# Neural trunk with RWKV time mixing, gated feed-forward and spatial gating

A Trainium2 kernel in Tile, and a series of changes to it. Each change is traced through the code, then its result is given.

The kernel keeps 512 tokens of width 1024 as four `[128, 1024]` tiles, and `rwkv` walks `PLAN` over four batches of two feature tiles each. Per batch it projects, forms decay and key terms, inverts small triangular blocks, builds chunk operators `MV`, scans eight chunks of 64 tokens, and ends with group norm, bonus and gate. TensorE forms most large products as three F32R products of hi and lo parts in PSUM tiles of one bank each, ScalarE and VectorE empty the banks, and DRAM tiles such as `Vd`, `Td` and `od` carry data between steps. Semaphores come from the order in which accesses are traced. Every SBUF or PSUM tile takes a slot of its tag at its first write and, when all of them are held, waits until an earlier tile of that tag has had its last access.

## The inputs

The reference program's inputs, by name, type and shape:

~~~text
x: float32 [1, 512, 1024]
norm_gains: float32 [2, 4, 1024]
rwkv_mix: float32 [1, 6, 1024]
rwkv_w_rkv: float32 [1, 3, 1024, 1024]
rwkv_w0: float32 [1, 1024]
rwkv_w1: float32 [1, 1024, 64]
rwkv_w2: float32 [1, 64, 1024]
rwkv_a0: float32 [1, 1024]
rwkv_a1: float32 [1, 1024, 64]
rwkv_a2: float32 [1, 64, 1024]
rwkv_g1: float32 [1, 1024, 160]
rwkv_g2: float32 [1, 160, 1024]
rwkv_k_k: float32 [1, 1024]
rwkv_k_a: float32 [1, 1024]
rwkv_r_k: float32 [1, 16, 64]
rwkv_gn_w: float32 [1, 1024]
rwkv_gn_b: float32 [1, 1024]
rwkv_w_o: float32 [1, 1024, 1024]
sgu_w_in: float32 [1, 1024, 2048]
sgu_b_in: float32 [1, 2048]
sgu_ln_w: float32 [1, 1024]
sgu_ln_b: float32 [1, 1024]
sgu_ws: float32 [1, 8, 128, 128]
sgu_bs: float32 [1, 8, 128]
sgu_w_out: float32 [1, 1024, 1024]
ffn_w_gate: float32 [2, 1024, 2816]
ffn_w_up: float32 [2, 1024, 2816]
ffn_w_down: float32 [2, 2816, 1024]
~~~

## The kernel

This version passes the check below. Parts that the changes do not touch are left out, as marked.

~~~python
from contextlib import ExitStack
import concourse.bass as bass
import concourse.tile as tile
from concourse import mybir
from concourse.masks import make_identity
F32 = mybir.dt.float32
F32R = mybir.dt.float32r
I32 = mybir.dt.int32
AF = mybir.ActivationFunctionType
ALU = mybir.AluOpType
P = 128
T = 512
D = 1024
KT = D // P
TT = T // P
H2 = 8
C = 64
NC = T // C
DFF = 2816
NJ = DFF // P
RMS_EPS = 1e-6
GN_EPS = 64e-5
LN_EPS = 1e-5
LN_HALF = -0.6931471805599453
BANKS_RWKV = dict(pa=(0,), pl=(1, 2), pt=(3, 4), pb=(5, 6), pe=(0, 7, 3, 4), us=(0,), yp=(7,), mp=(5,), pf=(6,),
                  h0=(1, 3, 5, 7), h1=(2, 4, 0, 6), tr=(1, 2))
BANKS = dict(pa=(3, 4, 0, 7), pb=(1, 2, 5, 6), h0=(1, 2, 5, 6), h1=(3, 4, 0, 7), tr=(1, 2, 5, 6))
SLOTS = 17
E2 = 7
PLAN = "P0 E0 P1 P2 E1 P3 I0 E2 E3 X0 O0 V0 O1 V1 S0 I1 O2 V2 S1 N0 V3 O3 S2 N1 N2 S3 N3".split()
XV = "xxeeesss"
XSLOTS = 13
LAG = 2
DECAY = 0.5 * 0.6065306597126334
class Norm:
    def __init__(self, trunk, col):
        self.k, self.col = trunk, col
        self.hT, self.xts, self.y = [], [], []
    def step(self, tt, xt):
        k, nc = self.k, self.k.nc
# ... lines 41 to 51 left out
    def finish(self):
        k = self.k
        junk = k.sm.tile([P, D], F32, name="hn", tag="hn", bufs=2)
        for xt in self.xts:
            s = [k.sumsq(xt[:, c:c + 512], junk[:, c:c + 512]) for c in (0, 512)]
            y = k.sm.tile([P, 1], F32, name="y2", tag="y2", bufs=8)
            self.y.append(k.rsqrt1(s[1], k.part(s[0], 1.0 / D, RMS_EPS), 1.0 / D, y))
    def row(self):
        k, nc = self.k, self.k.nc
        t = k.sm.tile([P, D], F32, name="hn", tag="hn", bufs=2)
        yb, dg = t[:, 0:T], t[:, T:2 * T]
        pt = k.bank("tr", "yb")
        for tt in range(TT):
            nc.gpsimd.tensor_scalar(dg[:, tt * P:(tt + 1) * P], k.ident, self.y[tt][:, 0:1], None, op0=ALU.mult)
        nc.tensor.matmul(pt, k.ones, dg, start=True, stop=True)
        nc.scalar.copy(yb, pt)
        return yb
class Trunk:
    def __init__(self, ctx, tc, ins, out):
# ... lines 71 to 75 left out
        self.const = ep(tc.tile_pool(name="const", bufs=1))
        self.wp = ep(tc.tile_pool(name="wp", bufs=2))
        self.xp = ep(tc.tile_pool(name="xp", bufs=TT))
        self.f0p = ep(tc.tile_pool(name="f0p", bufs=2))
        self.gp = ep(tc.tile_pool(name="gp", bufs=2))
        self.sm = ep(tc.tile_pool(name="sm", bufs=4))
        self.sp = ep(tc.tile_pool(name="sp", bufs=1))
        self.wx, self.nw = None, 0
        self.side = nc.vector
        self.ps = ep(tc.tile_pool(name="ps", bufs=1, space=bass.MemoryType.PSUM))
        self.tags, self.turn = BANKS_RWKV, {}
        self.ident = self.const.tile([P, P], F32, name="ident")
        make_identity(nc, self.ident)
        self.ones = self.const.tile([P, P], F32, name="ones")
        nc.gpsimd.memset(self.ones, 1.0)
        nc.scalar.activation(self.small("rr"), self.ones[:, 0:1], AF.Sqrt)
    def bank(self, tag, name):
        use = self.tags[tag]
        n = self.turn.get(use, 0)
        self.turn[use] = n + 1
        return self.ps.tile([P, 512], F32, name=name, tag=f"b{use[n % len(use)]}", bufs=1)
    def pa(self, name="pa"):
        return self.bank("pa", name)
    def pb(self, name="pb"):
        return self.bank("pb", name)
    def accs(self, half):
        return [self.bank("h1" if half else "h0", "acc") for _ in range(TT)]
    def slot(self, shape, dt, name, tag="s"):
        if tag == "x":
            return self.sx.tile(shape, dt, name=name, tag="x", bufs=XSLOTS)
        return self.sp.tile(shape, dt, name=name, tag="s", bufs=SLOTS)
    def split(self, hi, lo, src):
        self.nc.scalar.copy(hi, src)
        self.nc.vector.tensor_tensor(lo, src, hi.bitcast(F32), op=ALU.subtract)
    def weight(self, src, pool=False, spare=None):
        nc = self.nc
        shape = [P] + list(src.shape[1:])
        raw = self.wp.tile(shape, F32, name="wraw", tag="wraw", bufs=2)
        nc.sync.dma_start(out=raw, in_=src)
        self.nw += 1
        wp = self.wx if self.wx and self.nw % 2 else self.wp
        if spare:
            hi, lo = (spare(n, shape, F32R) for n in ("whi", "wlo"))
        else:
            hi = wp.tile(shape, F32R, name="whi", tag="whi", bufs=2)
            lo = wp.tile(shape, F32R, name="wlo", tag="wlo", bufs=2)
        if pool:
            nc.scalar.copy(hi, raw)
            nc.gpsimd.tensor_tensor(lo, raw, hi.bitcast(F32), op=ALU.subtract)
        else:
            self.split(hi, lo, raw)
        return hi, lo
    def mm3(self, out, lhs, rhs, start, stop):
        mm = self.nc.tensor.matmul
        mm(out, lhs[0], rhs[0], start=start, stop=False)
        mm(out, lhs[0], rhs[1], start=False, stop=False)
        mm(out, lhs[1], rhs[0], start=False, stop=stop)
    def rsqrt(self, ss, n, scale, eps):
        nc, sm = self.nc, self.sm
        v = nc.vector
        a = sm.tile([P, n], F32, name="nr_a", tag="nr_a")
        v.tensor_scalar(a, ss, scale, eps, op0=ALU.mult, op1=ALU.add)
        h = sm.tile([P, n], I32, name="nr_h", tag="nr_h")
        v.tensor_scalar(h, a.bitcast(I32), 1, None, op0=ALU.arith_shift_right)
        y = sm.tile([P, n], F32, name="nr_y", tag="nr_y")
        v.tensor_scalar(y.bitcast(I32), h, -1.0, float(0x5F3759DF), op0=ALU.mult, op1=ALU.add)
        t = sm.tile([P, n], F32, name="nr_t", tag="nr_t")
# ... lines 143 to 147 left out
    def bcast_row(self, row):
        t = self.gp.tile([P, D], F32, name="gain", tag="gain", bufs=2)
        self.nc.gpsimd.dma_start(out=t, in_=row.partition_broadcast(P))
        return t
    def small(self, name):
        return self.sm.tile([P, 1], F32, name=name, tag=name, bufs=6 if name in ("rc", "rh") else 4)
    def sumsq(self, src, junk):
        s = self.small("ss")
        self.nc.scalar.activation(junk, src, AF.Square, accum_out=s)
        return s
    def part(self, s, scale, eps):
        g = self.side
        c, h = self.small("rc"), self.small("rh")
        g.tensor_scalar(c, s, scale, eps, op0=ALU.mult, op1=ALU.add)
        g.tensor_scalar(h, s, -0.5 * scale, -0.5 * eps, op0=ALU.mult, op1=ALU.add)
        return c, h
    def rsqrt1(self, s, part, scale, y=None):
        nc, v = self.nc, self.nc.vector
        c, h = part
        r, m, t = (self.small(n) for n in ("rr", "rm", "rt"))
        y = self.small("ry") if y is None else y
        nc.scalar.activation(r, s, AF.Sqrt, scale=scale, bias=c[:, 0:1])
        self.side.tensor_scalar(m, s, -0.5 * scale, h[:, 0:1], op0=ALU.mult, op1=ALU.add)
        v.reciprocal(r, r)
        v.scalar_tensor_tensor(t, r, m[:, 0:1], r, op0=ALU.mult, op1=ALU.mult)
        v.scalar_tensor_tensor(y, t, 1.5, r, op0=ALU.add, op1=ALU.mult)
        return y
    def rows_T(self, xt, bank):
        for q in range(2):
            pt = bank("ptr")
            for j in range(4):
                kt = q * 4 + j
                self.nc.tensor.transpose(pt[:, j * P:(j + 1) * P], xt[:, kt * P:(kt + 1) * P], self.ident)
            yield [(q * 4 + j, pt[:, j * P:(j + 1) * P]) for j in range(4)]
    def prenorm(self, col):
        return Norm(self, col)
    def start_x(self, xts, norm):
        for tt in range(TT):
            norm.step(tt, xts[tt])
        norm.finish()
    def out_proj(self, acts, wrows, nk, row, xts, store=None, tail=3, norm=None, spare=None):
# ... lines 189 to 195 left out
        def mms(half, k, tt, w):
            tok = slice(tt * P, (tt + 1) * P)
            hi, lo = acts(k)
            self.mm3(accs[half][tt], (hi[:, tok], lo[:, tok]), w, k == 0, k == nk - 1)
        def unit(half, u):
            own = spare if half and u < nu - late[1] else None
            hi, lo = self.weight(wrows(u)[:, :, cols[half]], spare=own)
            return [(2 * u + j, (hi[:, j, :], lo[:, j, :])) for j in range(2)]
        def first(half):
            accs[half] = self.accs(half)
            for u in range(nu - late[half]):
                for k, w in unit(half, u):
                    for tt in range(TT):
                        mms(half, k, tt, w)
        def post0(tt, junk):
            acc = accs[0][tt]
            s = self.sumsq(acc, junk)
            if tt % 2 == 0:
                f0.append(self.f0p.tile([P, 2, 512], F32, name="f0", tag="f0", bufs=2))
            v.tensor_tensor(f0[-1][:, tt % 2, :], acc, gain[:, cols[0]], op=ALU.mult)
            part.append(self.part(s, 1.0 / D, RMS_EPS))
            if tt == (0 if spare else TT - 1):
                nc.scalar.activation(junk[:, 0:1], part[tt][0], AF.Sqrt)
        def post1(tt, hn):
            acc, lo, hi = accs[1][tt], hn[:, 0:512], hn[:, 512:1024]
            s = self.sumsq(acc, lo)
            v.tensor_tensor(hi, acc, gain[:, cols[1]], op=ALU.mult)
            y = self.rsqrt1(s, part[tt], 1.0 / D)
            for f, c in ((f0[tt // 2][:, tt % 2, :], cols[0]), (hi, cols[1])):
                v.scalar_tensor_tensor(xts[tt][:, c], f, y[:, 0:1], xts[tt][:, c], op0=ALU.mult, op1=ALU.add)
                if store is not None and tt == TT - 1:
                    nc.sync.dma_start(out=store[tt * P:(tt + 1) * P, c], in_=xts[tt][:, c])
            if store is not None and tt < TT - 1:
                nc.sync.dma_start(out=store[tt * P:(tt + 1) * P, :], in_=xts[tt])
        hn_tile = lambda: self.sm.tile([P, D], F32, name="hn", tag="hn", bufs=2)
# ... lines 231 to 250 left out
    def ffn(self, li, xts, norm, store=None, nxt=None):
# ... lines 252 to 258 left out
        def products(j, ws, acc, a, b):
            for w, ps in zip(ws, acc):
                for kt in range(KT):
                    self.mm3(ps[:, a:b], (w[0][:, kt, :], w[1][:, kt, :]), (hT[kt][:, 0, a:b], hT[kt][:, 1, a:b]),
                             kt == 0, kt == KT - 1)
        first = []
        for j in range(NJ):
# ... lines 266 to 275 left out
            sg = self.fp.tile([P, T], F32, name="sg", tag="sg", bufs=1)
# ... lines 277 to 285 left out
    def load_features(self):
# ... lines 287 to 294 left out
        for n, group in enumerate(groups):
            size = sum(cnt for _, _, cnt in group)
            rows = self.slot([P, D], F32, "frows")[0:size, 0:P]
            vecT = self.const.tile([P, size], F32, name=f"vecT{n}")
# ... lines 299 to 306 left out
        def turn(n):
            vecT, rows, size = turns[n]
            pt = self.bank("pl", "vt")
            nc.tensor.transpose(pt[:, 0:size], rows, self.ident[0:size, 0:size])
            nc.vector.tensor_copy(vecT, pt[:, 0:size])
        turn(0)
        self.features = lambda: turn(1)
    def rwkv(self, x0, nxt):
# ... lines 315 to 317 left out
        with ExitStack() as ctx:
            ep = ctx.enter_context
            rp = ep(tc.tile_pool(name="rp", bufs=1))
            dp = ep(tc.tile_pool(name="dp", bufs=1, space=bass.MemoryType.DRAM))
            Vd = dp.tile([T, D], F32, name="Vd")
            sa = [dp.tile([P, 2, NC, 2, C], F32, name="sa") for _ in range(4)]
            sb = [dp.tile([P, 2, NC, 2, C], F32, name="sb") for _ in range(4)]
            od = dp.tile([KT, P, T], F32, name="od")
            Td = [dp.tile([P, 16, C], F32, name="Td") for _ in range(4)]
            def e(name, shape=(P, T), dt=F32):
                return rp.tile(list(shape), dt, name=name, tag="e", bufs=2)
            def el(name, shape=(P, T), dt=F32):
                return rp.tile(list(shape), dt, name=name, tag="el", bufs=2)
            def e2(name, shape=(P, 2, T), dt=F32):
                return rp.tile(list(shape), dt, name=name, tag="e2", bufs=E2)
            def s4(name, shape, dt=F32):
                return self.slot(shape, dt, name)
            def xslot(name, shape, dt=F32):
                return self.xp.tile(shape, dt, name=name, tag="x", bufs=TT)
            def gslot(name, shape):
                return self.gp.tile(shape, F32, name=name, tag="gain", bufs=2)
            mk2 = rp.tile([P, 2, C], F32, name="mk2")
# ... lines 340 to 344 left out
            mkl = rp.tile([P, C], F32, name="mkl")
# ... lines 346 to 349 left out
            rmask = rp.tile([P, NC, C], mybir.dt.bfloat16, name="rmask")
            g.memset(rmask, 1.0)
            g.memset(rmask[:, :, 0:1], 0.0)
            bones = rp.tile([P, P], F32, name="bones")
# ... lines 354 to 356 left out
            lnh = rp.tile([P, 1], F32, name="lnh")
            g.memset(lnh, LN_HALF)
            hsel = rp.tile([P, 2], F32, name="hsel")
# ... lines 360 to 362 left out
            id32 = rp.tile([P, 32], F32, name="id32")
# ... lines 364 to 366 left out
            LA = rp.tile([P, 2, 2, NC, 32], F32, name="LA")
            LB = rp.tile([P, 2, 2, NC, 32], F32, name="LB")
            f16 = rp.tile([P, 1], F32, name="f16")
# ... lines 370 to 393 left out
            halfb = rp.tile([P, 2, KT], F32, name="halfb")
            v.tensor_scalar(halfb[:, 0, :], self.vec["rwkv_w0"], 0.5, None, op0=ALU.mult)
            v.tensor_scalar(halfb[:, 1, :], self.vec["rwkv_a0"], -0.5, None, op0=ALU.mult)
            hka = rp.tile([P, 2, KT], F32, name="hka")
            v.tensor_scalar(hka[:, 0, :], self.vec["rwkv_k_a"], -1.0, None, op0=ALU.mult)
            v.tensor_scalar(hka[:, 1, :], self.vec["rwkv_k_a"], -1.0, 2.0, op0=ALU.mult, op1=ALU.add)
            nkk = rp.tile([P, KT], F32, name="nkk")
# ... lines 401 to 403 left out
            omix = rp.tile([P, 48], F32, name="omix")
# ... lines 405 to 408 left out
            def mixed(c, kt):
                t = e("xs")
                if xx:
                    v.scalar_tensor_tensor(t, xx[kt // 2][:, kt % 2, :], mixv(c, kt), hk(kt), op0=ALU.mult, op1=ALU.add)
                    return t
                a.activation(t, hk(kt), AF.Copy, scale=omixv(c, kt))
                v.scalar_tensor_tensor(t, hs(kt), mixv(c, kt), t, op0=ALU.mult, op1=ALU.add)
                return t
            def mixed_split(c, where):
                r = []
                for kt in range(KT):
                    t = mixed(c, kt)
                    new = dict(x=xslot, s=s4, e=e2)[where[kt]]
                    s = new("xsp", [P, 2, T], F32R)
                    self.split(s[:, 0, :], s[:, 1, :], t)
                    r.append(s)
                return r
# ... lines 426 to 445 left out
            hid = rp.tile([P, 2, T], F32R, name="hid", tag="hid", bufs=1)
            self.split(hid[:, 0, :], hid[:, 1, :], hf)
            def feat_proj(w, xs, p):
                acc = self.bank("pl", "proj")
                hi, lo = self.weight(w.rearrange("(kt p) n -> p kt n", p=P)[:, :, p * P:(p + 1) * P])
                for kt in range(KT):
                    self.mm3(acc, (hi[:, kt, :], lo[:, kt, :]), (xs[kt][:, 0, :], xs[kt][:, 1, :]), kt == 0, kt == KT - 1)
                return acc
            def kr_proj(b):
                o = []
                for w, xs, n in ((wrkv[1], xk, "k"), (wrkv[0], xr, "r")):
                    t = e2(n)
                    for q in q2:
                        a.copy(t[:, q, :], feat_proj(w, xs, 2 * b + q))
                    o.append(t)
                return o
            sg = rp.tile([P, 2, T], F32R, name="sg")
            sgb = rp.tile([96, T], F32R, name="sgb")
# ... lines 464 to 511 left out
            def small_split(name, src_fn, b):
                raw = rp.tile([P, 2 * P], F32, name=name, tag="ss_raw", bufs=1)
                src_fn(raw, slice(b * 2 * P, (b + 1) * 2 * P))
                hi = rp.tile([P, 2 * P], F32R, name=name + "h", tag="ss_hi", bufs=2)
                lo = rp.tile([P, 2 * P], F32R, name=name + "l", tag="ss_lo", bufs=2)
                self.split(hi, lo, raw)
                return hi, lo
            def load_wa2(raw, cs):
                nc.sync.dma_start(out=raw[0:64], in_=i["rwkv_w2"][0][:, cs])
                nc.sync.dma_start(out=raw[64:128], in_=i["rwkv_a2"][0][:, cs])
            def load_g2(raw, cs):
                nc.sync.dma_start(out=raw, in_=i["rwkv_g2"][0][0:P, cs])
# ... lines 524 to 526 left out
            def early(b, k, r):
                with tc.high_priority():
                    wh, wl = small_split("wa2", load_wa2, b)
                    pc = rp.tile([P, 2, NC], F32, name="pc", tag="pc", bufs=4)
                    pr = lambda q: 2 * b + q
                    fcs = lambda q: slice(q * P, (q + 1) * P)
                    tw, ta = (self.f0p.tile([P, 2, T], F32, name=n, tag="f0", bufs=2) for n in ("tw", "ta"))
                    for q in q2:
                        acc = self.bank("pe", "w")
                        self.mm3(acc, (wh[0:64, fcs(q)], wl[0:64, fcs(q)]), (hid[0:64, 0, :], hid[0:64, 1, :]), True, True)
                        a.activation(tw[:, q, :], acc, AF.Tanh, scale=0.5, bias=halfb[:, 0, pr(q):pr(q) + 1])
                    for q in q2:
                        acc = self.bank("pe", "a")
                        self.mm3(acc, (wh[64:128, fcs(q)], wl[64:128, fcs(q)]), (hid[64:128, 0, :], hid[64:128, 1, :]), True, True)
                        a.activation(ta[:, q, :], acc, AF.Tanh, scale=-0.5, bias=halfb[:, 1, pr(q):pr(q) + 1])
                    v.tensor_scalar(flat(tw), flat(tw), 1.0, None, op0=ALU.add)
# ... lines 543 to 558 left out
                    for q in q2:
                        a.activation(ri[:, q, :], k[:, q, :], AF.Square, scale=fv("rwkv_k_k", pr(q)))
                        ssp = self.bank("pe", "ssp")
                        mm(ssp, bones, ri[:, q, :], start=True, stop=True)
                        v.tensor_scalar(ri[:, q, :], ssp, 1e-24, None, op0=ALU.max)
                    a.activation(flat(ri), flat(ri), AF.Ln)
# ... lines 565 to 573 left out
                    for q in q2:
                        ll = self.bank("pe", "ll")
                        for c in range(NC):
                            for hd in range(2):
                                mm(ll[head[hd], c * C:(c + 1) * C], kk[head[hd], q, c * C:(c + 1) * C], ma[head[hd], q, c * C:(c + 1) * C],
                                   start=True, stop=True)
                        lv = ll.rearrange("p (c t) -> p c t", t=C)
                        for z in (0, 64):
# ... lines 582 to 585 left out
                    for q in q2:
                        v.scalar_tensor_tensor(ta[:, q, :], r[:, q, :], fv("rwkv_r_k", pr(q)), kp[:, q, :], op0=ALU.mult, op1=ALU.mult)
                        for c in range(NC):
                            tt, par = c // 2, c % 2
                            mm(bps[par * 64:par * 64 + 64, (tt * 2 + q) * 2:(tt * 2 + q) * 2 + 2], ta[:, q, c * C:(c + 1) * C],
                               hsel, start=True, stop=True)
                    BN = rp.tile([P, TT, 2, 2], F32, name="bn", tag="bn", bufs=4)
                    v.tensor_copy(BN.rearrange("p t q h -> p (t q h)"), bps[:, 0:16])
# ... lines 594 to 597 left out
                    for hd in range(2):
                        for n, t in ((hd, kk), (1 - hd, kp)):
                            nc.sync.dma_start(out=sb[b][head[hd], :, :, n, :].rearrange("p q c t -> p (q c) t"), in_=sv(t)[head[hd]])
                    return dict(pc=pc, BN=BN)
            def inverses(n):
                Dm = self.sm.tile([P, 2, 528], F32, name="hn", tag="hn", bufs=2)
                g.memset(full(Dm), 0.0)
                g.memset(Dm.rearrange("p b r -> p (b r)")[:, 0:1024:33], 1.0)
                LX = e2("LX", (P, 2, 528))
# ... lines 607 to 611 left out
                for j in range(15):
                    m = 15 - j
                    tm = rp.tile([P, 2, 64], F32, name="tm", tag="tm", bufs=1)
                    tv = tm[:, :, 0:m * (j + 1)].rearrange("p b (i c) -> p b i c", c=j + 1)
                    v.tensor_tensor(tv, LXd[:, :, j + 1:16, j:j + 1].broadcast_to([P, 2, m, j + 1]),
                                    Dmd[:, :, j:j + 1, 0:j + 1].broadcast_to([P, 2, m, j + 1]), op=ALU.mult)
                    v.tensor_tensor(Dmd[:, :, j + 1:16, 0:j + 1], Dmd[:, :, j + 1:16, 0:j + 1], tv, op=ALU.add)
                Dn = self.sm.tile([P, 32, 32], F32, name="hn", tag="hn", bufs=2)
# ... lines 620 to 624 left out
            def merge(b, LAu, LBu, Dn, Dt):
# ... lines 626 to 630 left out
                for u in range(16):
                    for z, hd, x in quarters:
                        mm(Qp[z:z + 32, u * 32:(u + 1) * 32], LAu[z:z + 32, u, :], Dn[z:z + 32, u, :], start=True, stop=True)
                Qs = el("Qs", (P, 16, 32))
                v.tensor_tensor(Qs, Qp.rearrange("p (u s) -> p u s", s=32), id32.unsqueeze(1).broadcast_to([P, 16, 32]), op=ALU.add)
                Np = self.bank("pt", "Np")
                Tp = self.bank("pt", "Tp")
                for u in range(16):
                    for z in (0, 64):
                        mm(Np[z:z + 32, u * 32:(u + 1) * 32], Dt[z:z + 32, u, :], Qs[z:z + 32, u, :], start=True, stop=True)
                for u in range(16):
                    for z, hd, x in quarters:
                        mm(Tp[z:z + 32, u * 32:(u + 1) * 32], Qs[z:z + 32, u, :], Dt[z:z + 32, u, :], start=True, stop=True)
                Dn2 = el("Dn2", (P, 16, 32))
                for z in (0, 64):
                    a.copy(Dn2[z:z + 32].rearrange("p u s -> p (u s)"), Np[z:z + 32, :])
                for z, hd, x in quarters:
                    (a.copy if x else v.tensor_copy)(Tt[z:z + 32, :, 32 * x:32 * x + 32],
                                                     Tp[z:z + 32, :].rearrange("p (u t) -> p u t", t=32))
                Q2p = self.bank("pt", "Q2p")
                for u in range(16):
                    for z in (0, 64):
                        mm(Q2p[z + 32:z + 64, u * 32:(u + 1) * 32], LBu[z:z + 32, u, :], Dn2[z:z + 32, u, :], start=True, stop=True)
                Q2 = el("Q2", (P, 16, 32))
                a.copy(Q2[32:64].rearrange("p u s -> p (u s)"), Q2p[32:64, :])
                v.tensor_copy(Q2[96:128].rearrange("p u s -> p (u s)"), Q2p[96:128, :])
                T2p = self.bank("pt", "T2p")
                for u in range(16):
                    for z in (0, 64):
                        mm(T2p[z:z + 32, u * 32:(u + 1) * 32], Q2[z + 32:z + 64, u, :], Tt[z + 32:z + 64, u, 32:64], start=True, stop=True)
                for z, cp in ((0, a.copy), (64, v.tensor_copy)):
                    cp(Tt[z:z + 32, :, 32:64], T2p[z:z + 32, :].rearrange("p (u t) -> p u t", t=32))
                nc.sync.dma_start(out=Td[b], in_=Tt)
            def operands(b, o):
                Tt = s4("Tt", [P, 16, C])
                nc.sync.dma_start(out=Tt, in_=Td[b])
                MV = o["MV"] = {}
                idh = [self.ident[h, h] for h in head]
                for hh in range(2):
                    ar, st = (e2(n, (P, 2, 4, 2, C)) for n in ("ar", "st"))
                    for t, src in ((ar, sa), (st, sb)):
                        nc.sync.dma_start(out=t.rearrange("p q c n t -> p q (c n t)"),
                                          in_=src[b][:, :, 4 * hh:4 * hh + 4].rearrange("p q c n t -> p q (c n t)"))
                    for q in q2:
                        mv = MV[hh, q] = s4("MV", [P, 4, 2, 2, C])
                        mts = gslot("MVt", [P, 2, 4, 2, C])
                        mo, mt = mts[:, 0].rearrange("p c x t -> p x c t", x=2), mts[:, 1]
                        W = s4("W", [P, 3, 4, C])
                        R = [self.bank("pl", "R") for _ in range(2)]
                        for cc in range(4):
                            for h in range(2):
                                mm(R[h][:, cc * C:(cc + 1) * C], st[head[h], q, cc].rearrange("p n t -> p (n t)"),
                                   ar[head[h], q, cc, 1, :], start=True, stop=True)
                        for h in range(2):
                            v.tensor_tensor(W[:, 1 + h], R[h][:, 0:4 * C].rearrange("p (c t) -> p c t", t=C),
                                            mk2[:, 1:2, :].broadcast_to([P, 4, C]), op=ALU.mult)
                        A = self.bank("pl", "A").rearrange("p (x c t) -> p x c t", x=2, c=4)
                        for cc in range(4):
                            for h in range(2):
                                mm(A[head[h], 1, cc, :], ar[head[h], q, cc, 0, :], st[head[h], q, cc, 1 - h, :], start=True, stop=True)
                            for h in range(2):
                                mm(A[head[h], 0, cc, :], ar[head[h], q, cc, 0, :], idh[h], start=True, stop=True)
                        v.tensor_tensor(mo[:, 1], A[:, 1], mkl.unsqueeze(1).broadcast_to([P, 4, C]), op=ALU.mult)
                        a.copy(mo[:, 0], A[:, 0])
                        B = self.bank("pl", "bT")
                        for cc in range(4):
                            for h in range(2):
                                mm(B[head[h], cc * C:(cc + 1) * C], st[head[h], q, cc, h, :], idh[h], start=True, stop=True)
                        a.copy(W[:, 0].rearrange("p c t -> p (c t)"), B[:, 0:4 * C])
                        mp = self.bank("mp" if b else "pt", "mp").rearrange("p (c x t) -> p c x t", c=4, x=2)
                        for cc in range(4):
                            for x in range(2):
                                for h in range(2):
                                    mm(mp[head[h], cc, h if x == 0 else 1 - h, :], Tt[head[h], q * NC + 4 * hh + cc, :], mo[head[h], x, cc, :],
                                       start=True, stop=True)
                        a.copy(mt.rearrange("p c x t -> p (c x t)"), mp.rearrange("p c x t -> p (c x t)"))
                        G = [self.bank("pt", "G").rearrange("p (c x t) -> p c x t", c=4, x=2) for _ in range(2)]
                        for cc in range(4):
                            for h in range(2):
                                mm(G[h][:, cc], mt[head[h], cc].rearrange("p x t -> p (x t)"), W[head[h], 0:2 + h:1 + h, cc, :],
                                   start=cc == 0, stop=False)
                            for h in range(2):
                                mm(G[h][head[h], cc, 0, :], idh[h], idh[h], start=False, stop=False)
                            for h in range(2):
                                mm(G[h][head[1 - h], cc, 0, :], st[head[h], q, cc, 1 - h, :], idh[h], start=False, stop=False)
                            for h in range(2):
                                mm(G[h][head[h], cc, 1, :], idh[h], ar[head[h], q, cc, 1, :], start=False, stop=cc == 3)
                        for cc in range(4):
                            for h in range(2):
                                mm(G[h][head[1 - h], cc, 1, :], self.ident[:, head[1 - h]], W[:, 1 + h, cc, :], start=False, stop=cc == 3)
                        for h, cp in ((0, a.copy), (1, v.tensor_copy)):
                            cp(mv[:, :, :, h], G[h])
            def scan(b, o, then=None):
                MV, pc = o["MV"], o["pc"]
                Y = xslot("Y", [P, TT, 2, P])
                def new_su(c):
                    su = rp.tile([P, 2, 2, C], F32, name="su", tag="su", bufs=4)
                    vv = Vd[c * C:(c + 1) * C, 2 * b * P:2 * b * P + 2 * P].rearrange("t (q h v) -> t q h v", q=2, h=2)
                    for hd in range(2):
                        nc.sync.dma_start(out=su[64 * (1 - hd):64 * (1 - hd) + 64, :, hd, :], in_=vv[:, :, hd, :])
                        if c == 0:
                            g.memset(su[64 * hd:64 * hd + 64, :, hd, :], 0.0)
                    return su
                su = new_su(0)
                for c in range(NC):
                    hh, cc = c // 4, c % 4
                    tt, par = c // 2, c % 2
                    if c < NC - 1:
                        nsu = new_su(c + 1)
                        us = self.bank("us", "us")
                        for q in q2:
                            for hd in range(2):
                                rows = slice(64 * hd, 64 * hd + 64)
                                mm(us[rows, q * C:(q + 1) * C], MV[hh, q][:, cc, 0, hd, :], su[:, q, hd, :], start=True, stop=True)
                        v.tensor_tensor(nsu[0:64, :, 0, :], us[0:64, 0:2 * C].rearrange("p (q v) -> p q v", q=2),
                                        pc[0:64, :, c:c + 1].broadcast_to([64, 2, C]), op=ALU.mult)
                        for q in q2:
                            a.activation(nsu[64:128, q, 1, :], us[64:128, q * C:(q + 1) * C], AF.Copy,
                                         scale=pc[64:128, q, c:c + 1])
                    if par == 0:
                        yp = self.bank("yp", "Yp")
                    yr = slice(64 * par, 64 * par + 64)
                    for q in q2:
                        for hd in range(2):
                            yc = slice(q * P + hd * C, q * P + hd * C + C)
                            mm(yp[yr, yc], MV[hh, q][:, cc, 1, hd, :], su[:, q, hd, :], start=True, stop=True)
                    if par == 1:
                        a.copy(Y[:, tt].rearrange("p q f -> p (q f)"), yp[:, 0:2 * P])
                    if c < NC - 1:
                        su = nsu
                    if then and c == NC // 2 - 1:
                        then(Y)
                return Y
            def group_norm(Y, tts):
# ... lines 765 to 768 left out
                mu = self.sm.tile([P, n4], F32, name="mu", tag="mu", bufs=2)
                v.tensor_reduce(mu, y4, axis=mybir.AxisListType.X, op=ALU.add)
                v.tensor_scalar(mu, mu, 1.0 / 64, None, op0=ALU.mult)
                v.tensor_tensor(y4, y4, mu.unsqueeze(2).broadcast_to([P, n4, C]), op=ALU.subtract)
                sq = self.sm.tile([P, n4, C], F32, name="hn", tag="hn", bufs=2)
                a.activation(sq.rearrange("p q v -> p (q v)"), yf, AF.Square)
                va = self.sm.tile([P, n4], F32, name="va", tag="va", bufs=2)
                v.tensor_reduce(va, sq, axis=mybir.AxisListType.X, op=ALU.add)
                rs = self.rsqrt(va, n4, 1.0 / 64, GN_EPS)
                v.tensor_tensor(y4, y4, rs.unsqueeze(2).broadcast_to([P, n4, C]), op=ALU.mult)
            def bonus(b, o):
                fs = slice(b * 2 * P, (b + 1) * 2 * P)
                Vn = self.sm.tile([P, TT, 2, 2, C], F32, name="hn", tag="hn", bufs=2)
                nc.sync.dma_start(out=Vn.rearrange("p t q h v -> p t (q h v)"),
                                  in_=Vd.rearrange("(t p) f -> p t f", p=P)[:, :, fs])
                obs = []
                for q in range(2):
                    v.tensor_tensor(Vn[:, :, q], Vn[:, :, q], o["BN"][:, :, q].unsqueeze(3).broadcast_to([P, TT, 2, C]), op=ALU.mult)
                    vt = self.bank("pf", "vt")
                    for tt in range(TT):
                        nc.tensor.transpose(vt[:, tt * P:(tt + 1) * P], Vn[:, tt, q].rearrange("p h v -> p (h v)"), self.ident)
                    ob = (el if b == 3 else e)("ob")
                    a.activation(ob, vt, AF.Identity, bias=fv("rwkv_gn_b", 2 * b + q))
                    obs.append(ob)
                return obs
            def gate_weights(b):
                fs = slice(b * 2 * P, (b + 1) * 2 * P)
                gh, gl = small_split("g2", load_g2, b)
                raw = rp.tile([96, 2 * P], F32, name="g2r", tag="ss_raw", bufs=1)
                for r in (0, 32, 64):
                    nc.sync.dma_start(out=raw[r:r + 32], in_=i["rwkv_g2"][0][P:160, fs])
                gx = rp.tile([96, 2 * P], F32R, name="g2x", tag="g2x", bufs=2)
                a.copy(gx, raw)
                v.tensor_tensor(gx[32:64], raw[32:64], gx[32:64].bitcast(F32), op=ALU.subtract)
                return gh, gl, gx
            def gated(b, Y, q, ob, w, tts):
                tok = slice(tts[0] * P, (tts[-1] + 1) * P)
                n = len(tts) * P
                gh, gl, gx = w
                fc = slice(q * P, (q + 1) * P)
                yt = self.bank("pf", "yt")
                for j, tt in enumerate(tts):
                    nc.tensor.transpose(yt[:, j * P:(j + 1) * P], Y[:, tt, q, :], self.ident)
                v.scalar_tensor_tensor(ob[:, tok], yt[:, 0:n], fv("rwkv_gn_w", 2 * b + q), ob[:, tok], op0=ALU.mult, op1=ALU.add)
                gps = self.bank("pf", "gate")
                self.mm3(gps[:, 0:n], (gh[:, fc], gl[:, fc]), (sg[:, 0, tok], sg[:, 1, tok]), True, False)
                mm(gps[:, 0:n], gx[:, fc], sgb[:, tok], start=False, stop=True)
                v.tensor_tensor(ob[:, tok], gps[:, 0:n], ob[:, tok], op=ALU.mult)
            def finish(b, o, Y):
                tts = (0, 1, 2, 3)
                group_norm(Y, tts)
                w = gate_weights(b)
                for q, ob in enumerate(bonus(b, o)):
                    gated(b, Y, q, ob, w, tts)
                    nc.sync.dma_start(out=od[2 * b + q], in_=ob)
            OB, GW = [], []
            def finish_half(b, o, Y, tts):
                group_norm(Y, tts)
                for q, ob in enumerate(OB):
                    gated(b, Y, q, ob, GW[0], tts)
            g_hidden()
            xk = mixed_split(1, "xxxxssss")
            xr, kr, ops, Y = None, {}, {}, {}
            for n in PLAN:
                f, b = n[0], int(n[1])
                if f == "P":
# ... lines 835 to 840 left out
                elif f == "X":
                    xs = mixed_split(2, XV)
                elif f == "V":
                    v_proj(xs, [b])
# ... lines 845 to 848 left out
                elif f == "S":
                    if b == 3:
                        GW.append(gate_weights(b))
                        OB.extend(bonus(b, ops[b]))
                    Y[b] = scan(b, ops[b], (lambda y: finish_half(b, ops[b], y, (0, 1))) if b == 3 else None)
                elif b == 3:
                    finish_half(b, ops[b], Y[b], (2, 3))
                else:
                    finish(b, ops[b], Y[b])
            oT = {}
            def acts(k):
                if k not in oT:
                    if k < 6 and k % 2 == 0:
                        oraw = s4("oraw", [P, 2, T])
                        nc.sync.dma_start(out=oraw, in_=od[k:k + 2].rearrange("q p t -> p q t"))
                        oT["raw"] = [oraw[:, 0, :], oraw[:, 1, :]]
                    oT[k] = s4("oT", [P, 2, T], F32R)
                    src = OB[k - 6] if k >= 6 else oT["raw"][k % 2]
                    for tok in (slice(0, 256), slice(256, 512)) if k >= 6 else (slice(0, 512),):
                        self.split(oT[k][:, 0, tok], oT[k][:, 1, tok], src[:, tok])
                return oT[k][:, 0, :], oT[k][:, 1, :]
            xts = [self.xp.tile([P, D], F32, name="x", tag="x", bufs=TT) for _ in range(TT)]
            for t in range(TT):
                nc.sync.dma_start(out=xts[t], in_=i["x"][0, t * P:(t + 1) * P, :])
            wo = i["rwkv_w_o"][0].rearrange("(u j p) n -> u p j n", p=P, j=2)
            norm = self.prenorm("g02") if nxt else None
            self.out_proj(acts, lambda u: wo[u], KT, i["norm_gains"][0, 1], xts, norm=norm, spare=e2)
            return xts, norm
    def sgu(self, xts, norm, nxt):
        nc, i = self.nc, self.i
        v, a, g = nc.vector, nc.scalar, nc.gpsimd
        mm = nc.tensor.matmul
        w_in = i["sgu_w_in"][0]
        hT = norm.hT
# ... lines 883 to 886 left out
        for q in range(2):
            pt = self.pa("wst")
            for j in range(4):
                nc.tensor.transpose(pt[:, j * P:(j + 1) * P], wsr[:, q * 4 + j, :], self.ident)
            a.copy(wsT[:, q * 4:q * 4 + 4, :].rearrange("p g i -> p (g i)"), pt)
        bv = self.bcast_row(i["sgu_b_in"][0, D:2 * D])
        vt = [self.slot([P, D], F32, "vt", "x") for _ in range(TT)]
        sums = [[], []]
        for half in range(2):
# ... lines 896 to 906 left out
            for tt in range(TT):
                v.scalar_tensor_tensor(vt[tt][:, hc], acc[tt], norm.y[tt][:, 0:1], bv[:, hc], op0=ALU.mult, op1=ALU.add)
                s = self.sm.tile([P, 1], F32, name="vs", tag="vs", bufs=8)
# ... lines 910 to 912 left out
        for tt in range(TT):
            mu = self.sm.tile([P, 2], F32, name="lmu", tag="lmu")
            v.tensor_tensor(mu[:, 0:1], sums[0][tt], sums[1][tt], op=ALU.add)
            v.tensor_scalar(mu[:, 1:2], mu[:, 0:1], -1.0 / D, None, op0=ALU.mult)
            junk = self.sm.tile([P, D], F32, name="hn", tag="hn", bufs=2)
# ... lines 918 to 934 left out
        for m in range(8):
            acc = self.pa("s")
            for tt in range(TT):
                mm(acc[:, tt * P:(tt + 1) * P], vt[tt][:, m * P:(m + 1) * P], wsT[:, m, :], start=True, stop=True)
            t = self.fp.tile([P, T], F32, name="sg", tag="sg", bufs=1)
            v.tensor_tensor(t.rearrange("p (b i) -> p b i", i=P), acc.rearrange("p (b i) -> p b i", i=P),
                            bs[:, m * P:(m + 1) * P].unsqueeze(1).broadcast_to([P, TT, P]), op=ALU.add)
            v.tensor_tensor(t, t, uT[m // 2][:, m % 2, :], op=ALU.mult)
            act = self.slot([P, 2, T], F32R, "act", "x" if m < 3 else "s")
            self.split(act[:, 0, :], act[:, 1, :], t)
            acts.append(act)
        wo = i["sgu_w_out"][0].rearrange("(u j p) n -> u p j n", p=P, j=2)
        self.out_proj(lambda k: (acts[k][:, 0, :], acts[k][:, 1, :]), lambda u: wo[u], KT, i["norm_gains"][1, 1], xts, tail=2, norm=nxt)
def build(tc, ins, out, only=None):
    with ExitStack() as ctx:
        k = Trunk(ctx, tc, ins, out)
        nc = tc.nc
        xts = [k.xp.tile([P, D], F32, name="x", tag="x", bufs=TT) for t in range(TT)]
# ... lines 953 to 958 left out
        if only != "rwkv":
            k.tags = BANKS
            k.fp = ctx.enter_context(tc.tile_pool(name="fp", bufs=1))
            k.wx = ctx.enter_context(tc.tile_pool(name="wx", bufs=2))
            k.sx = ctx.enter_context(tc.tile_pool(name="sx", bufs=1))
        def begin(col, norm):
            if norm is None:
                norm = k.prenorm(col)
                k.start_x(xts, norm)
            return norm
# ... lines 969 to 981 left out
_INS = ["x", "norm_gains", "rwkv_mix", "rwkv_w_rkv", "rwkv_w0", "rwkv_w1", "rwkv_w2", "rwkv_a0", "rwkv_a1", "rwkv_a2",
# ... lines 983 to 985 left out
_OUTS = [((1, 512, 1024), "float32")]
def kernel(**inputs):
# ... lines 988 to 992 left out
    for name in _INS:
        arr = np.ascontiguousarray(inputs[name])
        arrays[f"in_{name}_dram"] = arr
        ins[name] = nc.dram_tensor(f"in_{name}_dram", arr.shape, mybir.dt.from_np(arr.dtype), kind="ExternalInput").ap()
    outs = [nc.dram_tensor(f"out_{n}_dram", shape, mybir.dt.from_np(np.dtype(dt)), kind="ExternalOutput").ap()
# ... lines 998 to 1003 left out
~~~

## The check

Each version is built for the chip and then run in the instruction-level simulator with its race detector on. The run must end, and the outputs must be finite and agree with the reference within bounds. A version can fail by a data race (a PSUM bank conflict among them), a semaphore race, a deadlock, NaN or inf, wrong values, a read of memory that it has not written, or a refusal by the build. The simulator fills memory that was never written with NaN and refuses most reads of bytes that still belong to an earlier tile. Tile gives a tile its slot at its first write; tiles of one tag take their slots in the order in which the code first writes them, while other ready work may be reordered; a deadlock over slots is found when the kernel is built.

## Change 1, to the kernel above

~~~diff
--- before.py
+++ after.py
@@ -714,10 +714,9 @@
                             for h in range(2):
                                 mm(G[h][head[1 - h], cc, 0, :], st[head[h], q, cc, 1 - h, :], idh[h], start=False, stop=False)
                             for h in range(2):
-                                mm(G[h][head[h], cc, 1, :], idh[h], ar[head[h], q, cc, 1, :], start=False, stop=cc == 3)
-                        for cc in range(4):
+                                mm(G[h][head[h], cc, 1, :], idh[h], ar[head[h], q, cc, 1, :], start=False, stop=False)
                             for h in range(2):
-                                mm(G[h][head[1 - h], cc, 1, :], self.ident[:, head[1 - h]], W[:, 1 + h, cc, :], start=False, stop=cc == 3)
+                                mm(G[h][head[1 - h], cc, 1, :], idh[1 - h], W[head[1 - h], 1 + h, cc, :], start=False, stop=True)
                         for h, cp in ((0, a.copy), (1, v.tensor_copy)):
                             cp(mv[:, :, :, h], G[h])
             def scan(b, o, then=None):
~~~

The change moves the last G matmul into the main cc loop, contracts it over the 64 rows head[1 - h] of W instead of all 128, and alters the stop flags. Two things are to be checked: whether idh[1 - h] with W[head[1 - h]] adds the same values to the same partitions of G[h], and whether each G column block still accumulates correctly with start only at cc == 0.

`self.ident[:, head[1 - h]]` has ones only in rows `head[1 - h]`, so the old product picked those 64 rows of `W` and added zeros for the others. `idh[1 - h]` with `W[head[1 - h], 1 + h, cc, :]` delivers the same rows to the same output partitions, so the values agree. The array rows differ: the old matmul spanned all 128, the new one only the row tile at partition 64·(1 − h).

The `start=cc == 0` matmul writes 128 partitions and clears the bank's bits once. Blocks 1 to 3 find clear bits, overwrite, then add, and each moved matmul follows its block's first write. By these bits the values still accumulate correctly.

Take h = 0, cc = 0. The `st` matmul reads partitions 0–63 and writes partitions 64–127 of `G[0]`. Four matmuls later the moved one reads partitions 64–127 and writes the same bank and partitions, with no wait between. The Trainium skill's page "PSUM — Partial Sum Buffer" states that two row tiles of one tiling mode may not write one bank and quadrant unsynchronised. This is a race, and at 64 columns also a chip error.

Verdict: it fails with a data race.

Result: the version failed with a data race.

~~~text
PsumBankConflict: PSUM bank conflict (core 0): PE WRITE(G_2293) and the earlier PE WRITE(G_2293) both use PSUM bank 3, partitions 64-95, and nothing orders them: the earlier instruction is PE instruction #1373 and engine PE is only synchronized with PE instructions through #1362. PSUM collision: two Tensor Engine matmuls from different row tiles (stationary operands at SBUF partitions 0 and 64, tiling mode 64x64) write the same PSUM bank quadrant (partitions 64-127 and 64-127) without ordering. The PE array runs different row tiles of one tiling mode concurrently; on trn2 this is NRT error 1004 (PSUM_COLLISION) at 4 or more fp32 columns per matmul and silently wrong sums at 1-2 columns. Order the two with a semaphore wait, or put them on different banks. (neuron-cc's scheduler fences such pairs, in a pass concourse does not run; Tile serializes the accesses to each PSUM bank.)
[cut]
~~~

## Change 2, to the kernel above

~~~diff
--- before.py
+++ after.py
@@ -27,7 +27,7 @@
 BANKS = dict(pa=(3, 4, 0, 7), pb=(1, 2, 5, 6), h0=(1, 2, 5, 6), h1=(3, 4, 0, 7), tr=(1, 2, 5, 6))
 SLOTS = 17
 E2 = 7
-PLAN = "P0 E0 P1 P2 E1 P3 I0 E2 E3 X0 O0 V0 O1 V1 S0 I1 O2 V2 S1 N0 V3 O3 S2 N1 N2 S3 N3".split()
+PLAN = "P0 E0 P1 P2 E1 P3 I0 E2 E3 X0 O0 V0 V1 V2 V3 O1 S0 I1 O2 S1 N0 O3 S2 N1 S3 N2 N3".split()
 XV = "xxeeesss"
 XSLOTS = 13
 LAG = 2
~~~

The change reorders PLAN so that V0 to V3 run together right after O0, O1 precedes S0, and S3 precedes N2. Two things are to be checked: whether finish(2) can obtain its ss_hi, ss_lo, g2x and ob slots while GW[0] and OB are still held for the last finish_half, and whether the "s" slots suffice when operands(1) writes its MV tiles before scan(0) has read those of operands(0).

S3 runs `GW.append(gate_weights(b))` and `OB.extend(bonus(b, ops[b]))`. The first holds one "ss_hi", one "ss_lo" and one "g2x" slot of two each; the second holds both "el" slots, since `ob = (el if b == 3 else e)("ob")`. The call before it is N1's, and the `gated` calls of batch 1 read those tiles without needing anything from batch 2 or 3. The other slot of each tag therefore falls free for finish(2). Its two `ob` tiles use "e", which batch 1 leaves after `nc.sync.dma_start(out=od[2 * b + q], in_=ob)`. N3 allocates none of these tags.

One `operands` call writes one `Tt`, four `MV` and four `W` tiles, nine "s" tiles. `XV` puts three xs tiles there, and operands(0) leaves four `MV`. At O1 that makes at most 3 + 4 + 9 = 16 of 17, even if no `Tt` or `W` of O1 dies early. O2 follows S0 in the code, and `scan` takes only "x", "su" and PSUM slots, never "s". scan(0) can thus always finish and free its four `MV` tiles for O2.

Verdict: it passes the check.

Result: the version passed the check.

## Change 3, to the kernel above

~~~diff
--- before.py
+++ after.py
@@ -787,7 +787,7 @@
                     vt = self.bank("pf", "vt")
                     for tt in range(TT):
                         nc.tensor.transpose(vt[:, tt * P:(tt + 1) * P], Vn[:, tt, q].rearrange("p h v -> p (h v)"), self.ident)
-                    ob = (el if b == 3 else e)("ob")
+                    ob = e("ob")
                     a.activation(ob, vt, AF.Identity, bias=fv("rwkv_gn_b", 2 * b + q))
                     obs.append(ob)
                 return obs
@@ -797,7 +797,7 @@
                 raw = rp.tile([96, 2 * P], F32, name="g2r", tag="ss_raw", bufs=1)
                 for r in (0, 32, 64):
                     nc.sync.dma_start(out=raw[r:r + 32], in_=i["rwkv_g2"][0][P:160, fs])
-                gx = rp.tile([96, 2 * P], F32R, name="g2x", tag="g2x", bufs=2)
+                gx = rp.tile([96, 2 * P], F32R, name="g2x", tag="g2x", bufs=1)
                 a.copy(gx, raw)
                 v.tensor_tensor(gx[32:64], raw[32:64], gx[32:64].bitcast(F32), op=ALU.subtract)
                 return gh, gl, gx
~~~

The change allocates ob for b == 3 from tag "e" instead of "el" and cuts tag "g2x" from two buffers to one. Two things are to be checked: whether both "e" slots are released by finish(2) before bonus(3) writes OB and are not needed again while OB lives, and whether the gx of each gate_weights call has its last read before the next call first writes its own.

The printed writers of tag "e" are `mixed` and `bonus`. N2 writes two `ob` tiles, and finish(2) ends each with `nc.sync.dma_start(out=od[2 * b + q], in_=ob)`, its last read. S3 follows N2, so OB takes the two slots when those stores are done. A `vt` of bonus(3) that waits for them holds the one bank of `pf=(6,)`, but first writes of a tag keep code order, so every `yt` and `gate` of finish(2) has had that bank already. After S3, `finish_half` allocates no "e" tile, `acts` only reads OB, and `spare=e2` is another tag.

The calls of `gate_weights` come in the order N0, N1, N2, S3. Each `gx` is read by `mm(gps[:, 0:n], gx[:, fc], sgb[:, tok], start=False, stop=True)`. For batches 0 to 2 both reads, q = 0 and 1, stand inside the same `finish`, ahead of the next call, and need nothing from it. The next `a.copy(gx, raw)` waits for them and then proceeds. Batch 3's `gx` serves both `finish_half` calls, and no call follows it, so one buffer suffices.

Verdict: it passes the check.

Result: the version passed the check.

## Change 4, to the kernel above

~~~diff
--- before.py
+++ after.py
@@ -27,8 +27,8 @@
 BANKS = dict(pa=(3, 4, 0, 7), pb=(1, 2, 5, 6), h0=(1, 2, 5, 6), h1=(3, 4, 0, 7), tr=(1, 2, 5, 6))
 SLOTS = 17
 E2 = 7
-PLAN = "P0 E0 P1 P2 E1 P3 I0 E2 E3 X0 O0 V0 O1 V1 S0 I1 O2 V2 S1 N0 V3 O3 S2 N1 N2 S3 N3".split()
-XV = "xxeeesss"
+PLAN = "P0 E0 P1 P2 E1 P3 I0 E2 E3 X0 O0 V0 O1 V1 S0 I1 O2 V2 S1 N0 O3 V3 S2 N1 S3 N2 N3".split()
+XV = "xxxeesss"
 XSLOTS = 13
 LAG = 2
 DECAY = 0.5 * 0.6065306597126334
~~~

The change puts O3 before V3 and S3 before N2 in PLAN, and moves one xs tile from tag "e2" to the xp tag "x". Two things are to be checked: whether scan(1) can obtain a slot for Y given three xs tiles and Y[0] in the four "x" slots, and whether finish(2) can obtain its "g2x", "ss_hi" and "ss_lo" slots while GW[0] is held.

`XV` now gives three xs tiles tag "x", and Y[0] takes the fourth of `bufs=TT` slots. scan(1) first writes its Y at c = 1 in `a.copy(Y[:, tt].rearrange("p q f -> p (q f)"), yp[:, 0:2 * P])` and must wait there. Y[0] has its last reads in finish(0), the transposes of `gated`. N0 stands after S1 in the code but uses "hn", "ss_hi", "ss_lo", "g2x", "e" and bank 6, while scan(1) holds "su" slots and banks 0 and 7. No shared tag ties N0 behind S1, so N0 runs as ready work, Y[0] is released, and Y[1] takes its slot. V3 then reads xs for the last time before S2, which leaves three slots for Y[2] and Y[3].

"g2x", "ss_hi" and "ss_lo" have two buffers each, and `gate_weights` is called in the order N0, N1, S3, N2. GW[0] keeps one slot of each until N3. The other belongs to finish(1), whose `gated` calls read it without needing batch 2 or 3. finish(2) takes it, and N3 allocates none of these tags.

Verdict: it passes the check.

Result: the version passed the check.
